# A change to a kernel

A Trainium2 kernel in Tile for eight cores. Each change is traced through the code before it is run; then its result is given, and at the end why.

## The inputs

From the reference program:

~~~python
D_MODEL = 2048
BATCH = 1
SEQ = 256
DEPTH = 1
A_HEADS = 8
A_HEAD_DIM = 128
A_WIDTH = A_HEADS * A_HEAD_DIM
MOBA_BLOCK = 256
MOBA_TOPK = 3
MOBA_Q_CHUNK = 16
ROPE_THETA = 500000.0
ROPE_DIM = A_HEAD_DIM // 4
R_HEADS = 8
R_KEY_DIM = 128
R_VAL_DIM = 128
R_KWIDTH = R_HEADS * R_KEY_DIM
R_VWIDTH = R_HEADS * R_VAL_DIM
R_CHUNK = 64
N_BRANCH = 2
D_FF = 4 * D_MODEL
D_IN = 3 * A_WIDTH + 2 * R_KWIDTH + 2 * R_VWIDTH + N_BRANCH * D_MODEL
EPS = 1e-6
kernel_name = "hybrid_moba_hgrn2_gated_merge_block"
_drawn_inputs = setup_float32
def setup_float32(seed: int = 0) -> dict:
    key = jax.random.key(0)
    ks = jax.random.split(key, 16)
    f32 = jnp.float32
    def nrm(k, shape, fan_in):
        return jax.random.normal(k, shape, f32) * (fan_in ** -0.5)
    def gain(k, shape):
        return 1.0 + 0.02 * jax.random.normal(k, shape, f32)
    return {
        "x": jax.random.normal(ks[0], (BATCH, SEQ, D_MODEL), f32),
        "w_in": nrm(ks[1], (DEPTH, D_MODEL, D_IN), D_MODEL),
        "b_gate": 0.02 * jax.random.normal(ks[2], (DEPTH, N_BRANCH, D_MODEL), f32),
        "attn_norm_g": gain(ks[3], (DEPTH, D_MODEL)),
        "q_norm_g": gain(ks[4], (DEPTH, A_HEAD_DIM)),
        "k_norm_g": gain(ks[5], (DEPTH, A_HEAD_DIM)),
        "hgrn_lb_logits": 0.5 * jax.random.normal(ks[6], (DEPTH + 1, R_KWIDTH), f32),
        "hgrn_out_norm_g": gain(ks[7], (DEPTH, R_VAL_DIM)),
        "w_up_a": nrm(ks[8], (DEPTH, A_WIDTH, D_MODEL), A_WIDTH),
        "w_up_r": nrm(ks[9], (DEPTH, R_VWIDTH, D_MODEL), R_VWIDTH),
        "w_out": nrm(ks[10], (DEPTH, D_MODEL, D_MODEL), D_MODEL),
        "mlp_norm_g": gain(ks[11], (DEPTH, D_MODEL)),
        "w_mlp1": nrm(ks[12], (DEPTH, D_MODEL, D_FF), D_MODEL),
        "w_mlp2": nrm(ks[13], (DEPTH, D_FF, D_MODEL), D_FF),
    }
def setup_float32(seed=0):
    import zlib
    import numpy as np
    out = dict(_drawn_inputs(seed))
    spreads = {}
    factors = {'b_gate': 8.0,
     'attn_norm_g': 7.369,
     'q_norm_g': 8.0,
     'k_norm_g': 8.0,
     'hgrn_lb_logits': 2.976,
     'hgrn_out_norm_g': 31.956,
     'mlp_norm_g': 9.127}
    for name, (base, spread) in spreads.items():
        noise = np.random.default_rng([zlib.crc32(name.encode()), seed]).standard_normal(out[name].shape)
        drawn = base * np.exp(spread * noise) if base else spread * noise
        out[name] = jnp.asarray(drawn.astype(out[name].dtype))
    for name, factor in factors.items():
        out[name] = (out[name] * factor).astype(out[name].dtype)
    return out
def setup_inputs():
    return {k: jnp.asarray(v).astype(jnp.bfloat16) for k, v in setup_float32(0).items()}
~~~

## The kernel

This version passes the check below. Parts that the changes do not touch are left out, as marked.

~~~python
import numpy as np
import concourse.bass as bass
from concourse import mybir
from concourse.libnrt import PhysicalAddress, logical_to_physical_core_id
from concourse.replica_groups import get_dma_mask_from_physical
BF = mybir.dt.bfloat16
F32 = mybir.dt.float32
I8 = mybir.dt.int8
ACT = mybir.ActivationFunctionType
ALU = mybir.AluOpType
AX = mybir.AxisListType
EPS = 1e-6
CORES = ("core_a", "core_b", "hbm")
def input_shard_spec():
    return {
        "w_up_a": (None, None, CORES),
        "w_up_r": (None, None, CORES),
        "w_out": (None, None, CORES),
        "w_mlp1": (None, None, CORES),
        "b_gate": (None, None, CORES),
        "mlp_norm_g": (None, CORES),
        "hgrn_lb_logits": (None, CORES),
    }
P2, P3, P4, P5 = 31.8, 39.0, 45.4, 51.0
P6 = P5 + 16.8
LEVELS = ((23.1, 23.4, 23.75, 24.05, 24.75, 25.05), (23.85, 24.1, 24.5, 24.75, 25.2, 25.52),
          (24.6, 24.95, 25.2, 25.45, 26.3, 28.7421), (25.3, 25.6, 25.62, 25.64, 27.3, 28.7422),
          (25.7, 25.8, 25.82, 25.84, 28.76, 28.9), (26.32, 26.4, 26.42, 26.44, 29.02, 29.06),
          (28.733, 28.745, 28.75, 28.755, 29.07, 29.14), (28.95, 0, 28.97, 0, 29.2, 0))
ON_POOL = (0, 1, 2, 3, 5, 6)
LOADS_C = (19.3, 20.0)
LOADS_GAINS = 21.0
LOADS_G = (22.4, 23.6, 24.45, 24.46)
LOADS_GATE = ((25.9, 27.6), (28.7306, 28.9))
LOADS_UP = (29.18, 29.5)
LOADS_OUT = (36.2, 37.8)
LOADS_W1 = ((40.06, 0, 0, 4), (41.6, 0, 1, 4), (41.7, 0, 2, 4), (44.77, 0, 6, 2), (45.41, 0, 7, 2), (48.39, 1, 0, 4), (50.98, 1, 1, 4), (50.981, 1, 2, 4),
            (50.982, 1, 3, 4), (51.9, 2, 0, 8), (52.1, 2, 1, 8), (52.13, 3, 0, 8), (52.14, 3, 1, 8))
LOADS_W2L = ((53.1, 0, 0), (53.11, 0, 1), (54.1, 1, 0), (54.11, 1, 1), (55.0, 2, 0), (55.1, 2, 1))
FOLD = {(0, 0): 8, (0, 1): 8, (1, 0): 4, (1, 1): 5}
LOADS_W2G = ((69.4, 0, 0), (69.45, 1, 0), (76.2, 0, 1), (78.1, 1, 1))
def _tables():
    pos = np.arange(256, dtype=np.float32)
    inv = (500000.0 ** (-np.arange(0, 32, 2, dtype=np.float32) / 32)).astype(np.float32)
    ang = pos[:, None] * inv[None, :]
    cos = np.cos(ang).astype(np.float32).reshape(2, 128, 16)
    sin = np.sin(ang).astype(np.float32).reshape(2, 128, 16)
    rope = np.concatenate([cos, cos, -sin, sin], axis=2).transpose(1, 0, 2)
    s = np.arange(128)[:, None]
    masks = np.zeros((128, 8, 64), np.int8)
    for l in range(7):
        c = 1 << l
        masks[:, l] = s // c == np.repeat(np.arange(0, 128 // c, 2), c)[None, :]
    return np.ascontiguousarray(rope), masks
def _after(tc, later, first):
    tc.add_manual_dep(
        later.ins, first.ins.name,
        mybir.DependencyInfo(mybir.DependencyClass.Sync, mybir.DependencyReason.DATA),
        reason="a load issued behind an exchange",
    )
def kernel(tc, ins, outs):
    nc = tc.nc
    out = outs[0]
    V, S, G, T = nc.vector, nc.scalar, nc.gpsimd, nc.tensor
    rope_np, masks_np = _tables()
    rope_d = nc.inline_tensor(rope_np)
    masks_d = nc.inline_tensor(masks_np)
    steps = []
    def at(place):
        def add(fn):
            steps.append((place, len(steps), fn))
            return fn
        return add
    last = {}
    def mm(*args, **kw):
        last["pe"] = T.matmul(*args, **kw)
    def paced(place, *loads):
        def run():
            for load in loads:
                _after(tc, load(), last["pe"])
        steps.append((place, len(steps), run))
    def mms(place, calls, each, size=4):
        for i in range(0, len(calls), size):
            def run(part=calls[i:i + size]):
                for args, kw in part:
                    mm(*args(), **kw)
            steps.append((place + i * each, len(steps), run))
    ET = mybir.EngineType
    with tc.manual_schedule(engines={ET.PE, ET.DVE, ET.Activation, ET.Pool, ET.SP}), \
         tc.sbuf_pool(name="cst", bufs=1) as cst, \
         tc.sbuf_pool(name="wts", bufs=1) as wts, \
         tc.sbuf_pool(name="act", bufs=1) as act, \
         tc.sbuf_pool(name="rot", bufs=2) as rot, \
         tc.psum_pool(name="pmm", bufs=4) as pmm, \
         tc.psum_pool(name="psm", bufs=4) as psm:
        def sb(name, shape, dt=BF, pool=None, **kw):
            return (pool or act).tile(shape, dt, name=name, **kw)
        def mm_bank(name, shape):
            return pmm.tile(shape, F32, name=name, tag="mm")
        def sm_bank(name, shape, dt=F32):
            return psm.tile(shape, dt, name=name, tag="sm")
        e1 = [sb(f"e1_{b}", [128, 256]) for b in range(2)]
        r1 = [sb(f"r1_{b}", [128, 8, 256]) for b in range(2)]
        e2 = [sb(f"e2_0", [128, 2, 128]), [sb(f"e2_1{j}", [128, 128]) for j in range(2)]]
        r2 = [[sb(f"r2_0", [128, 8, 2, 128])], [sb(f"r2_1{j}", [128, 8, 128]) for j in range(2)]]
        e3 = [[sb(f"e3_{h}{j}", [128, 128]) for j in range(2)] for h in range(2)]
        r3 = [[sb(f"r3_{h}{j}", [128, 8, 128]) for j in range(2)] for h in range(2)]
        eq = sb("eq", [128, 2], F32)
        rq = sb("rq", [128, 8, 2], F32)
        eu = sb("eu", [128, 2, 256])
        ru = sb("ru", [128, 8, 2, 256])
        r4 = [[sb(f"r4_{h}{c}", [128, 8, 128]) for c in range(2)] for h in range(2)]
        r5 = [[sb(f"r5_{h}{c}", [128, 8, 128]) for c in range(2)] for h in range(2)]
        x1r = sb("x1r", [128, 2, 2, 128])
        rA = sb("rA", [128, 2, 256], F32)
        rB = sb("rB", [128, 2, 258], F32)
        rC = sb("rC", [128, 2, 2, 128])
        shared = [rA, rB, rC] + r1 + r2[0] + r2[1] + r3[0] + r3[1] + [rq, ru, x1r] + r4[0] + r4[1] + r5[0] + r5[1]
        with tc.collective(replica_groups=[list(range(8))], shared_outs=[t[:] for t in shared], sems=len(shared)) as cc:
            sem_of = {id(t): cc.sems[i] for i, t in enumerate(shared)}
            pids = {}
            at(9.2)(lambda: pids.__setitem__("v", nc.vector.partition_id()))
            def pair_swap(dst, src, copy_at, wait_at):
                @at(copy_at)
                def _():
                    own = bass.ds(pids["v"] % 2, 1)
                    V.tensor_copy(dst[:, own], src[:, own])
                at(wait_at)(lambda: cc.wait_inc(sem_of[id(dst)], 16, acquire=[dst[:]]))
            def swap(dst, src):
                for arm in tc.SwitchCoreId([mybir.EngineType.Pool], n=128):
                    me = arm.logical % 2
                    to = PhysicalAddress.from_phys(logical_to_physical_core_id(arm.logical + 1 - 2 * me, arm.node_id_4), node_id=arm.node_id_4)
                    mask = get_dma_mask_from_physical(arm.pa.phys, to.phys)
                    assert mask.bit_count() == 16
                    cc.remote_dma(dst[:, me], src[:, 1 - me], remote_sem=sem_of[id(dst)],
                                  pid=to.pnc, routing_id=to.rid, dma_engine_mask=mask)
            def to_ranks(dst, sends, got):
                for arm in tc.SwitchCoreId([ET.Pool], n=128):
                    rank = arm.logical % 8
                    at_phys = [logical_to_physical_core_id(arm.logical - rank + r, arm.node_id_4) for r in range(8)]
                    for r, d, src in sends(rank):
                        to = PhysicalAddress.from_phys(at_phys[r], node_id=arm.node_id_4)
                        cc.remote_dma(d, src, remote_sem=sem_of[id(dst)], pid=to.pnc, routing_id=to.rid,
                                      dma_engine_mask=get_dma_mask_from_physical(arm.pa.phys, to.phys))
                    n = sum(get_dma_mask_from_physical(at_phys[r], arm.pa.phys).bit_count() for r in got(rank))
                    if n:
                        cc.wait_inc(sem_of[id(dst)], n, acquire=[dst[:]])
            def gather(dst, src, pat="R p a t -> S p R a t"):
                n = cc.remote_dma_broadcast_einops(dst[:], src if isinstance(src, bass.AP) else src[:], remote_sem=sem_of[id(dst)], repeat=pat)
                cc.wait_inc(sem_of[id(dst)], n, acquire=[dst[:]])
            def part(e, h, j):
                return e[h][j][:] if isinstance(e[h], list) else e[h][:, j, :]
            def landed(r, h, k):
                return r[h][k % 2][:, k // 2, :] if len(r[h]) == 2 else r[h][0][:, k // 2, k % 2, :]
            def k_order(r, h):
                return list(range(16)) if len(r[h]) == 1 else list(range(0, 16, 2)) + list(range(1, 16, 2))
            def spread(e, r, h, j):
                if len(r[h]) == 2:
                    gather(r[h][j], e[h][j], "R p t -> S p R t")
                elif j == 1:
                    gather(r[h][0], e[h])
# ... lines 162 to 167 left out
            for c in range(2):
                for h in range(2):
                    nc.sync.dma_start(out=x[h][:, c * 1024:(c + 1) * 1024], in_=ins["x"][0, h * 128:(h + 1) * 128, c * 1024:(c + 1) * 1024])
            pid = nc.sync.partition_id()
            ident = sb("ident", [128, 128], pool=cst)
            G.memset(ident[:], 1.0)
            G.affine_select(out=ident[:], in_=ident[:], compare_op=ALU.is_equal, fill=0.0, base=0, pattern=[[-1, 128]], channel_multiplier=1)
            nc.gpsimd.dma_start(out=vec[16:20, :], in_=ins["b_gate"][0].rearrange("b (k p) -> (b k) p", p=128))
            nc.gpsimd.dma_start(out=vec[20:22, :], in_=ins["hgrn_lb_logits"][:, :])
            nc.gpsimd.dma_start(out=vec[22:23, :], in_=ins["hgrn_out_norm_g"][:, :])
            nc.gpsimd.dma_start(out=vec2[:], in_=ins["mlp_norm_g"][0, :].rearrange("(k p) -> k p", p=128))
            rope = sb("rope", [128, 2, 64], F32, pool=cst)
            identf = sb("identf", [128, 128], F32, pool=cst)
            G.tensor_copy(identf[:], ident[:])
            mhalf = sb("mhalf", [128, 4], F32, pool=cst)
            G.memset(mhalf[:], -0.5)
            ones_b = sb("ones_b", [128, 128], pool=cst)
            G.memset(ones_b[:], 1.0)
            AT = sb("AT", [128, 2, 128])
            G.memset(AT[:], 0.0)
            causal = sb("causal", [128, 128], pool=cst)
            G.memset(causal[:], 0.0)
            G.affine_select(out=causal[:], in_=causal[:], compare_op=ALU.is_ge, fill=-1e30, base=0, pattern=[[-1, 128]], channel_multiplier=1)
            masks = sb("masks", [128, 8, 64], I8, pool=cst)
            diag = sb("diag", [128, 1, 128], I8, pool=cst)
            G.tensor_copy(diag[:, 0, :], ident[:])
            def rsqrt(dst, src, mult, n):
                G.tensor_scalar(dst, src, mult, EPS, ALU.mult, ALU.add)
                G.tensor_tensor(dst, dst, mhalf[:, 0:n], ALU.pow)
            win = ins["w_in"]
            par = pid % 2
            def load_in(dst, col, width, a=0, n=16):
                return nc.sync.dma_start(out=dst[:, a:a + n, :], in_=win[0, a * 128:(a + n) * 128, bass.ds(pid * width + col, width)].rearrange("(k p) c -> p k c", p=128))
            def load_pair(dst, even_col, odd_col, a, n=8):
                c = pid * 128 + even_col + par * (odd_col - 128 - even_col)
                return nc.sync.dma_start(out=dst[:, a * n:(a + 1) * n, :], in_=win[0, a * n * 128:(a + 1) * n * 128, bass.ds(c, 256)].rearrange("(k p) c -> p k c", p=128))
            def load_k(dst, src, a, n=8):
                return nc.sync.dma_start(out=dst[:, a * n:a * n + n, :], in_=src[a * n * 128:(a + 1) * n * 128, :].rearrange("(k p) c -> p k c", p=128))
            wA = sb("wA", [128, 16, 256], pool=wts, tag="w8_0")
            wB = sb("wB", [128, 16, 256], pool=wts, tag="w8_1")
            wC = sb("wC", [128, 16, 256], pool=wts, tag="wig")
            wG = sb("wG", [128, 16, 128], pool=wts)
            wg = [sb(f"wg{b}", [128, 16, 256], pool=wts, tag=f"w8_{2 + b}") for b in range(2)]
            for a in range(4):
                load_pair(wA, 4096, 3072, a, 4)
            for a in range(2):
                load_pair(wB, 0, 1024, a)
            gains = sb("gains", [128, 2, 128], pool=cst)
            def load_gain(j, name):
                return nc.sync.dma_start(out=gains[:, j, :], in_=ins[name][0:1, :].to_broadcast([128, 128]))
            nc.sync.dma_start(out=rope[:], in_=rope_d[:, :, :])
            nc.sync.dma_start(out=masks[:], in_=masks_d[:, :, :])
            load_gain(0, "q_norm_g")
            xo = sb("xo", [128, 2, 256])
            xq = sb("xq", [128, 2, 2, 128])
            wupt = sb("wupt", [128, 2, 8, 256], pool=wts, tag="wup")
            wo = sb("wo", [128, 16, 256], pool=wts)
            w1 = [sb(f"w1_{i}", [128, 16, 256], pool=wts) for i in range(2)]
            up_names = ("w_up_a", "w_up_r")
            def load_up(b):
                return nc.sync.dma_start(out=wupt[:, b], in_=ins[up_names[b]][0].rearrange("(k p) c -> p k c", p=128))
            def load_w1(i, a, n):
                return load_k(w1[i], ins["w_mlp1"][0, :, i * 256:(i + 1) * 256], a, n)
            for a in range(2):
                paced(LOADS_C[a], lambda a=a: load_pair(wC, 5120, 2048, a))
            for q in range(4):
                paced(LOADS_G[q], lambda q=q: load_in(wG, 6144, 128, q * 4, 4))
            for b in range(2):
                for a in range(2):
                    paced(LOADS_GATE[b][a], lambda b=b, a=a: load_in(wg[1 - b], (9216, 7168)[b], 256, a * 8, 8))
            for b in range(2):
                paced(LOADS_UP[b], lambda b=b: load_up(b))
                paced(LOADS_OUT[b], lambda b=b: load_k(wo, ins["w_out"][0], b))
            @at(P2 + 2.9)
            def _():
                pid_s = nc.scalar.partition_id()
                for h in range(2):
                    S.copy(xo[:, h, :], x[h][:, bass.ds(pid_s * 256, 256)])
            @at(P2 + 3)
            def _():
                pid_s = nc.scalar.partition_id()
                for c in range(2):
                    for h in range(2):
                        S.copy(xq[:, c, h], x[h][:, bass.ds(pid_s * 128 + c * 1024, 128)])
            def _():
                pwm = mm_bank("pwm", [128, 256])
                for i in range(14):
                    T.matmul(pwm[:], warm[:, 0:128], warm[:], start=True, stop=True)
            at(9.1)(_)
            banks = {}
            col = sb("col", [128, 32], F32, pool=cst)
            @at(12.3)
            def _():
                pv = sm_bank("pv", [128, 16], BF)
                T.transpose(pv[:], vec[0:16, :], ident[0:16, 0:16])
                V.tensor_copy(col[:, 0:16], pv[:])
            hT = sb("hT", [128, 16, 256])
            ss = sb("ss", [128, 2, 2], F32)
            rs = sb("rs", [128, 2], F32)
            rsh = sb("rsh", [128, 2], F32)
            rs2 = sb("rs2", [128, 2], F32)
            junk = [sb(f"junk{i}", [128, 1032 if i == 1 else 1024], tag=f"j{i}")[:, 0:1024] for i in range(4)]
            hT_place = {(0, 0): 12.7, (0, 1): 13.4, (1, 0): 14.2, (1, 1): 15.0}
            def turn(c, h):
                m = 5 if c == 0 else 6
                k0 = c * 8
                pt = sm_bank("pt", [128, m, 128], BF)
                pu = pmm.tile([128, 8 - m, 128], BF, name="pt2", tag="mm")
                for k in range(8):
                    T.transpose(pt[:, k, :] if k < m else pu[:, k - m, :], x[h][:, (k0 + k) * 128:(k0 + k + 1) * 128], ident[:])
                V.tensor_tensor(hT[:, k0:k0 + m, h * 128:(h + 1) * 128], pt[:],
                                col[:, k0:k0 + m].unsqueeze(2).to_broadcast([128, m, 128]), ALU.mult)
                for k in range(m, 8):
                    S.activation(hT[:, k0 + k, h * 128:(h + 1) * 128], pu[:, k - m, :], ACT.Copy, scale=col[:, k0 + k:k0 + k + 1])
            for (c, h), p in hT_place.items():
                at(p)(lambda c=c, h=h: turn(c, h))
            @at(11.6)
            def _():
                for h in range(2):
                    S.activation(junk[h], x[h][:, 0:1024], ACT.Square, accum_out=ss[:, h, 0:1])
            dg = sb("dg", [128, 2, 2, 128], tag="tgt10")
            @at(16.5)
            def _():
                S.activation(junk[2], x[0][:, 1024:2048], ACT.Square, accum_out=ss[:, 0, 1:2])
                V.scalar_tensor_tensor(junk[3], x[1][:, 1024:2048], 1.0, x[1][:, 1024:2048], ALU.mult, ALU.mult, accum_out=ss[:, 1, 1:2])
                G.tensor_tensor(rs[:], ss[:, :, 0], ss[:, :, 1], ALU.add)
                rsqrt(rs[:], rs[:], 1.0 / 2048, 2)
            @at(19.0)
            def _():
                for h in range(2):
                    V.tensor_scalar(dg[:, 0, h, :], identf[:], rs[:, h:h + 1], None, ALU.mult)
                for h in range(2):
                    V.scalar_tensor_tensor(dg[:, 1, h, :], identf[:], rs[:, h:h + 1], dg[:, 0, h, :], ALU.mult, ALU.subtract)
                G.tensor_scalar(rsh[:], rs[:], 0.5, 0.0, ALU.mult, ALU.add)
                G.tensor_tensor(rs2[:], rs[:], rs[:], ALU.mult)
                G.tensor_scalar(rs2[:], rs2[:], 1.0 / 128, 0.0, ALU.mult, ALU.add)
            RB = sb("RB", [128, 256], F32)
            @at(20.57)
            def _():
                prb = sm_bank("prb", [128, 2, 128])
                for i in range(2):
                    T.matmul(prb[:], ones_b[:], dg[:, i], start=(i == 0), stop=(i == 1))
                S.copy(RB[:], prb[:].rearrange("p h t -> p (h t)"))
            hb = sb("hb", [128, 4], F32, pool=cst)
            lb = sb("lb", [128, 4], F32, pool=cst)
            paced(LOADS_GAINS, lambda: load_gain(1, "k_norm_g"))
            @at(19.45)
            def _():
                pv2 = sm_bank("pv2", [128, 23], BF)
                T.transpose(pv2[:], vec[:], ident[0:23, 0:23])
                banks["pv2"] = pv2
            @at(19.9)
            def _():
                V.tensor_copy(col[:, 16:23], banks["pv2"][:, 16:23])
                V.tensor_tensor(lb[:, 3:4], col[:, 20:21], col[:, 21:22], ALU.subtract)
                S.activation(lb[:, 3:4], lb[:, 3:4], ACT.Tanh, scale=0.5)
                V.tensor_scalar(hb[:], col[:, 16:20], 0.5, None, ALU.mult)
                V.tensor_scalar(lb[:, 0:1], lb[:, 3:4], 0.25, 0.75, ALU.mult, ALU.add)
                V.tensor_scalar(lb[:, 1:2], lb[:, 3:4], -0.25, 0.25, ALU.mult, ALU.add)
                V.tensor_scalar(lb[:, 2:3], lb[:, 3:4], 0.25, -0.25, ALU.mult, ALU.add)
            mg = sb("mg", [128, 2], F32, pool=cst)
            mgh = sb("mgh", [128, 2], F32, pool=cst)
            @at(33.5)
            def _():
                pv3 = sm_bank("pv3", [128, 2], BF)
                T.transpose(pv3[:], vec2[:], ident[0:2, 0:2])
                V.tensor_copy(mg[:], pv3[:])
                V.tensor_scalar(mgh[:], mg[:], 0.5, None, ALU.mult)
            def proj_calls(w, c0, ps, t0=0, n=256, ks=range(16)):
                return [((lambda k=k: (ps(), w[:, k, c0:c0 + 128], hT[:, k, t0:t0 + n])), dict(start=(k == 0), stop=(k == 15))) for k in ks]
            def tok_calls(w, ps, h):
                return [((lambda k=k: (ps(), hT[:, k, h * 128:(h + 1) * 128], w[:, k, :])), dict(start=(k == 0), stop=(k == 15))) for k in range(16)]
            def open_bank(place, key, shape):
                at(place)(lambda: banks.__setitem__(key, mm_bank(key, shape)))
            def bank(key):
                return lambda: banks[key][:]
            sA = sb("sA", [128, 2, 256], F32, tag="j0")
            sB = sb("sB", [128, 2, 258], F32, tag="j1")
            sC = sb("sC", [128, 2, 2, 128], tag="j2")
            for a in range(2):
                open_bank(15.4, f"pA{a}", [128, 256])
                mms(15.5 + a * 1.05, proj_calls(wA, a * 128, bank(f"pA{a}"), ks=range(8)), 0.131)
                mms(17.6 + a * 1.05, proj_calls(wA, a * 128, bank(f"pA{a}"), ks=range(8, 16)), 0.131)
                @at(18.4 + a * 1.05)
                def _(a=a):
                    S.copy(sA[:, a, :], banks[f"pA{a}"][:])
            @at(19.6)
            def _():
                swap(rA, sA)
            pair_swap(rA, sA, 20.5, 21.39)
            for h in range(2):
                open_bank(19.45 + h * 2.65, f"pB{h}", [128, 2, 128])
                mms(19.5 + h * 2.65, tok_calls(wB, bank(f"pB{h}"), h), 0.135)
                def evac(h=h):
                    pB = banks[f"pB{h}"]
                    dst = sB[:, :, h * 128:(h + 1) * 128]
                    S.copy(dst, pB[:])
                    for a in range(2):
                        jk = sb("jk", [128, 128], pool=rot)
                        if h == 0 or a == 0:
                            S.activation(jk[:], pB[:, a, :], ACT.Square, accum_out=sB[:, a, 256 + h:257 + h])
                        else:
                            V.scalar_tensor_tensor(jk[:], pB[:, a, :], 1.0, sB[:, a, h * 128:(h + 1) * 128], ALU.mult, ALU.mult, accum_out=sB[:, a, 256 + h:257 + h])
                at((22.7, 24.45)[h])(evac)
            @at(24.46)
            def _():
                swap(rB, sB)
            pair_swap(rB, sB, 24.97, 25.53)
            for h in range(2):
                open_bank(24.35 + h * 2.65, f"pC{h}", [128, 2, 128])
                mms(24.4 + h * 2.65, tok_calls(wC, bank(f"pC{h}"), h), 0.14)
                @at((26.7, 28.7325)[h])
                def _(h=h):
                    S.activation(sC[:, :, h, :], banks[f"pC{h}"][:], ACT.Copy, scale=rs[:, h:h + 1])
            @at(28.734)
            def _():
                swap(rC, sC)
            pair_swap(rC, sC, 29.061, 29.44)
            tg = sb("tg", [128, 2, 128], F32)
            gg = sb("gg", [128, 2, 128], F32)
            for h in range(2):
                open_bank((28.7304, 28.79)[h], f"pG{h}", [128, 128])
                for i, call in enumerate(tok_calls(wG, bank(f"pG{h}"), h)):
                    mms(((28.7305, 28.7308, 28.732, 28.77), (28.8, 28.81, 29.03, 29.08))[h][i // 4], [call], 0)
                @at((29.15, 29.21)[h])
                def _(h=h):
                    S.activation(tg[:, h, :], banks[f"pG{h}"][:], ACT.Tanh, scale=rsh[:, h:h + 1])
                @at(30.3 + h * 0.01)
                def _(h=h):
                    V.tensor_scalar(gg[:, h, :], tg[:, h, :], 1.0, None, ALU.add)
            f = sb("f", [128, 256], F32)
            KS = sb("KS", [128, 256], F32)
            Q = sb("Q", [128, 256], F32)
            QP = sb("QP", [128, 256], F32)
            tq = sb("tq", [128, 256], F32, tag="tgt11")
            tf = sb("tf", [128, 256], F32, tag="tgt00")
            QKd = sb("QKd", [128, 2, 256])
            tots = sb("tots", [128, 256], F32, tag="tgt01")
            AT7 = sb("AT7", [128, 128])
            @at(21.4)
            def _():
                V.tensor_tensor(rA[:, 0, :], rA[:, 0, :], RB[:], ALU.mult)
                S.activation(tf[:], rA[:, 0, :], ACT.Tanh, scale=0.5)
                V.tensor_tensor(rA[:, 1, :], rA[:, 1, :], RB[:], ALU.mult)
                S.activation(tq[:], rA[:, 1, :], ACT.Tanh, scale=0.5)
                G.tensor_scalar(KS[:], tf[:], lb[:, 2:3], lb[:, 1:2], ALU.mult, ALU.add)
                V.tensor_scalar(f[:], tf[:], lb[:, 1:2], lb[:, 0:1], ALU.mult, ALU.add)
                V.scalar_tensor_tensor(Q[:], tq[:], 1.0, rA[:, 1, :], ALU.add, ALU.mult)
                V.tensor_tensor(QP[:], Q[:], f[:], ALU.mult)
                G.tensor_copy(QKd[:, 0, :], Q[:])
            @at(22.9)
            def _():
                G.tensor_scalar(QKd[:, 1, :], tf[:], lb[:, 2:3], lb[:, 1:2], ALU.mult, ALU.add)
            @at(25.0)
            def _():
                pd = sm_bank("pd", [128, 2, 128])
                for h in range(2):
                    T.matmul(pd[:, h, :], QKd[:, 1, h * 128:(h + 1) * 128], QKd[:, 0, h * 128:(h + 1) * 128], start=True, stop=True)
                banks["pd"] = pd
            at(28.742)(lambda: V.copy_predicated(AT[:], diag[:].to_broadcast([128, 2, 128]), banks["pd"][:]))
            def tot(l):
                if l == 0:
                    return f[:].rearrange("p (b w) -> p b w", w=2)
                n = 256 >> l
                o = 256 - 2 * n
                return tots[:, o:o + n].rearrange("p (b w) -> p b w", w=2)
            def v4(t, c):
                return t[:].rearrange("p (b w c) -> p b w c", w=2, c=c)
            def level(l, cK, gK, cQ, gQ, prod, merge):
                c = 1 << l
                nb = 128 // c
                X = {}
                @at(cK)
                def _():
                    X[0] = sb("X", [128, 256], pool=rot, tag="X", bufs=6)
                    S.copy(v4(X[0], c)[:, :, 0, :], v4(KS, c)[:, :, 0, :])
                at(cQ)(lambda: S.copy(v4(X[0], c)[:, :, 1, :], v4(QP, c)[:, :, 1, :]))
                @at(prod)
                def _():
                    if l == 7:
                        p = sm_bank("pa7", [128, 128])
                        T.matmul(p[:], X[0][:, 0:128], X[0][:, 128:256], start=True, stop=True)
                        S.copy(AT7[:], p[:])
                        return
                    p = sm_bank("pa", [128, 2, 64])
                    for h in range(2):
                        T.matmul(p[:, h, :], X[0][:, h * 128:(h + 1) * 128],
                                 X[0][:, h * 128:(h + 1) * 128].rearrange("p (b w c) -> p b w c", w=2, c=c)[:, :, 1, :], start=True, stop=True)
                    X[1] = p
                if l == 7:
                    return
                @at(gK)
                def _():
                    t = tot(l)
                    V.tensor_tensor(v4(KS, c)[:, :, 0, :], v4(KS, c)[:, :, 0, :], t[:, :, 1:2].to_broadcast([128, nb, c]), ALU.mult)
                    if l < 6:
                        V.tensor_tensor(tot(l + 1).rearrange("p b w -> p (b w)"), t[:, :, 0], t[:, :, 1], ALU.mult)
                @at(gQ)
                def _():
                    E = G if l in ON_POOL else V
                    E.tensor_tensor(v4(QP, c)[:, :, 1, :], v4(QP, c)[:, :, 1, :], tot(l)[:, :, 0:1].to_broadcast([128, nb, c]), ALU.mult)
                def hi(ap):
                    return ap.rearrange("p h (b w c) -> p h b w c", w=2, c=c)[:, :, :, 1, :]
                at(merge)(lambda: V.copy_predicated(
                    hi(AT[:]), masks[:, l:l + 1, :].to_broadcast([128, 2, 64]).rearrange("p h (b c) -> p h b c", c=c),
                    X[1][:].rearrange("p h (b c) -> p h b c", c=c)))
            for l, place in enumerate(LEVELS):
                level(l, *place)
            scale = 128 ** -0.5
            qg = sb("qg", [128, 2, 2, 128], F32)
            rqk = sb("rqk", [128, 2, 2], F32)
# ... lines 479 to 484 left out
            def _():
                V.tensor_tensor(qg[:], rB[:, :, 0:256].rearrange("p j (h d) -> p j h d", h=2), gains[:, 0:2, :].unsqueeze(2).to_broadcast([128, 2, 2, 128]), ALU.mult)
            def tab(lo, n):
                return rope[:, :, lo:lo + n].unsqueeze(1).to_broadcast([128, 2, 2, n])
            for j_ in (1, 0):
                @at(25.54 if j_ else 26.45)
                def _(j=j_):
                    E = V if j else G
                    E.tensor_tensor(rqk[:, j, :], rB[:, j, 256:258], rs2[:], ALU.mult)
                    E.tensor_scalar(rqk[:, j, :], rqk[:, j, :], 1.0, EPS, ALU.mult, ALU.add)
                @at(25.645 if j_ else 26.451)
                def _(j=j_):
                    G.tensor_tensor(rqk[:, j, :], rqk[:, j, :], mhalf[:, 0:2], ALU.pow)
                    if j == 0:
                        G.tensor_tensor(rqk[:, j, :], rqk[:, j, :], rs[:], ALU.mult)
                        G.tensor_scalar(sqr[:], rqk[:, 0, :], scale, 0.0, ALU.mult, ALU.add)
            @at(25.75)
            def _():
                V.tensor_tensor(ra[:], qg[:, :, :, 0:32], tab(0, 32), ALU.mult)
                V.tensor_tensor(rb[:, :, :, 0:16], qg[:, :, :, 16:32], tab(32, 16), ALU.mult)
                V.tensor_tensor(rb[:, :, :, 16:32], qg[:, :, :, 0:16], tab(48, 16), ALU.mult)
            at(25.85)(lambda: V.tensor_tensor(qg[:, :, :, 0:32], ra[:], rb[:], ALU.add))
            @at(28.731)
            def _():
                pq = mm_bank("pq", [128, 256])
                for h in range(2):
                    T.transpose(pq[:, h * 128:(h + 1) * 128], qg[:, 0, h, :], identf[:])
                V.tensor_copy(qkT[:, 0, :], pq[:])
            @at(26.3)
            def _():
                for h in range(2):
                    V.tensor_scalar(qg[:, 1, h, :], qg[:, 1, h, :], rqk[:, 1, h:h + 1], rs[:, h:h + 1], ALU.mult, ALU.mult)
            @at(28.735)
            def _():
                pk = banks["pk"] = mm_bank("pk", [128, 256])
                for h in range(2):
                    T.transpose(pk[:, h * 128:(h + 1) * 128], qg[:, 1, h, :], identf[:])
# ... lines 522 to 525 left out
            for h in range(2):
                n = 128 * (h + 1)
                @at(28.95 + 0.05 * h)
                def _(h=h, n=n):
                    sc = sm_bank("sc", [128, 256])
                    banks[f"sc{h}"] = sc
                    T.matmul(sc[:, 0:n], qkT[:, 0, h * 128:(h + 1) * 128], qkT[:, 1, 0:n], start=True, stop=False, skip_group_check=True)
                    T.matmul(sc[:, n - 128:n], ident[:], causal[:], start=False, stop=True, skip_group_check=True)
                @at(28.955 + 0.05 * h)
                def _(h=h, n=n):
                    sc = banks[f"sc{h}"]
                    V.tensor_reduce(mx[:, h:h + 1], sc[:, 0:n], AX.X, ALU.max)
                    V.scalar_tensor_tensor(nsq[:, h:h + 1], mx[:, h:h + 1], -1.0, sqr[:, h:h + 1], ALU.mult, ALU.mult)
                    S.activation(pr[:, h, 0:n], sc[:, 0:n], ACT.Exp, bias=nsq[:, h:h + 1], scale=sqr[:, h:h + 1], accum_out=ls[:, h:h + 1])
                @at(29.061 + 0.002 * h)
                def _(h=h, n=n):
                    V.reciprocal(ls[:, h:h + 1], ls[:, h:h + 1])
                    V.tensor_scalar(pr[:, h, 0:n], pr[:, h, 0:n], ls[:, h:h + 1], None, ALU.mult)
            prT = sb("prT", [128, 3, 128], tag="prT")
            @at(29.45)
            def _():
                pp = sm_bank("pp", [128, 3, 128], BF)
                T.transpose(pp[:, 0, :], pr[:, 0, 0:128], ident[:])
                T.transpose(pp[:, 1, :], pr[:, 1, 0:128], ident[:])
                T.transpose(pp[:, 2, :], pr[:, 1, 128:256], ident[:])
                V.tensor_copy(prT[:], pp[:])
            @at(29.7)
            def _():
                po = sm_bank("po", [128, 2, 128])
                T.matmul(po[:, 0, :], rC[:, 1, 0, :], prT[:, 0, :], start=True, stop=True)
                T.matmul(po[:, 1, :], rC[:, 1, 0, :], prT[:, 1, :], start=True, stop=False)
                T.matmul(po[:, 1, :], rC[:, 1, 1, :], prT[:, 2, :], start=False, stop=True)
                banks["po"] = po
            at(29.95)(lambda: S.copy(e1[0][:], banks["po"][:].rearrange("p h t -> p (h t)")))
# ... lines 560 to 563 left out
            def _():
                por = sm_bank("por", [128, 2, 128])
                banks["por"] = por
                T.matmul(por[:, 0, :], AT[:, 0, :], rC[:, 0, 0, :], start=True, stop=True)
                T.matmul(por[:, 1, :], AT[:, 1, :], rC[:, 0, 1, :], start=True, stop=False)
                T.matmul(por[:, 1, :], AT7[:], rC[:, 0, 0, :], start=False, stop=True)
            @at(29.9)
            def _():
                por = banks["por"]
                for h in range(2):
                    jk2 = sb("jk2", [128, 128], pool=rot)
                    S.activation(jk2[:], por[:, h, :], ACT.Square, scale=0.5, accum_out=so[:, h:h + 1])
                V.tensor_scalar(ro[:], so[:], 16.0 / 128, 16.0 * EPS, ALU.mult, ALU.add)
                G.tensor_tensor(ro[:], ro[:], mhalf[:, 0:2], ALU.pow)
            @at(30.55)
            def _():
                for h in range(2):
                    V.scalar_tensor_tensor(orn[:, h, :], banks["por"][:, h, :], ro[:, h:h + 1], gg[:, h, :], ALU.mult, ALU.mult)
            @at(35.3)
            def _():
                pot = sm_bank("pot", [128, 2, 128], BF)
                for h in range(2):
                    T.transpose(pot[:, h, :], orn[:, h, :], ident[:])
                V.tensor_scalar(e1[1][:], pot[:].rearrange("p h t -> p (h t)"), col[:, 22:23], None, ALU.mult)
                gather(r1[1], e1[1], "R p t -> S p R t")
            @at(29.96)
            def _():
                gather(r1[0], e1[0], "R p t -> S p R t")
            tgt = {}
            def gate(place, h, b, cuts=None):
                ts = slice(h * 128, (h + 1) * 128)
                key = f"pgt{h}{b}"
                open_bank(cuts[0] - 0.01 if cuts else place - 0.01, key, [128, 2, 128])
                for j in range(2):
                    if cuts:
                        calls = proj_calls(wg[b], j * 128, (lambda j=j: banks[key][:, j, :]), h * 128, 128)
                        for i in range(4):
                            mms(cuts[4 * j + i], calls[4 * i:4 * i + 4], 0)
                        continue
                    mms(place + 1.05 * j, proj_calls(wg[b], j * 128, (lambda j=j: banks[key][:, j, :]), h * 128, 128), 0.066)
                @at(place + 2.15)
                def _():
                    gs = sb("gs", [128, 2, 128], F32, pool=rot)
                    V.tensor_tensor(gs[:], banks[key][:], RB[:, ts].unsqueeze(1).to_broadcast([128, 2, 128]), ALU.mult)
                    t = tgt[h, b] = sb(f"tgt{h}{b}", [128, 2, 128], F32, tag=f"tgt{h}{b}")
                    for j in range(2):
                        S.activation(t[:, j, :], gs[:, j, :], ACT.Tanh, bias=hb[:, 2 * b + j:2 * b + j + 1], scale=0.5)
            gate(P2, 0, 1, (29.18, 29.3, 29.44, 29.445, 29.65, 29.66, 31.0, 31.1))
            gate(P2 + 2.1, 0, 0)
            gate(P2 + 4.2, 1, 0)
            gate(P3 + 2.0, 1, 1)
            def up_merge(place, h):
                ts = slice(h * 128, (h + 1) * 128)
                m = {}
                def branch(b, j):
                    mb = m[b, j] = sb(f"mb{b}{j}", [128, 128], F32, pool=rot, tag=f"mb{b}{j}", bufs=1)
                    pu = mm_bank("pu", [128, 128])
                    for k in range(8):
                        mm(pu[:], wupt[:, b, k, j * 128:(j + 1) * 128], r1[b][:, k, ts], start=(k == 0), stop=(k == 7))
                    V.scalar_tensor_tensor(mb[:], tgt[h, b][:, j, :], 1.0, pu[:], ALU.add, ALU.mult)
                    if (1, j) in m and (0, j) in m:
                        V.tensor_tensor(part(e2, h, j), m[0, j][:], m[1, j][:], ALU.add)
                order = ((0, 0), (0, 1), (1, 0), (1, 1)) if h == 0 else ((0, 0), (1, 0), (0, 1), (1, 1))
                for i, (b, j) in enumerate(order):
                    at(place + 0.525 * i)(lambda b=b, j=j: branch(b, j))
                for j in range(2):
                    at(place + (1.1 if h == 1 and j == 0 else 2.1))(lambda j=j: spread(e2, r2, h, j))
            up_merge(P3, 0)
            up_merge(P3 + 4.2, 1)
            xoTm = sb("xoTm", [128, 2, 256], F32)
            @at(P3 + 5.2)
            def _():
                pxo = sm_bank("pxo", [128, 2, 256], BF)
                for h in range(2):
                    for j in range(2):
                        T.transpose(pxo[:, j, h * 128:(h + 1) * 128], xo[:, h, j * 128:(j + 1) * 128], ident[:])
                for j in range(2):
                    S.activation(xoTm[:, j, :], pxo[:, j, :], ACT.Copy, scale=mg[:, j:j + 1])
            d1T = sb("d1T", [128, 2, 256], tag="j0")
            def out_proj(place, h):
                ts = slice(h * 128, (h + 1) * 128)
                pw = {}
                ks = k_order(r2, h)
                def run(j):
                    pw[j] = mm_bank("pw", [128, 128])
                    for k in ks:
                        mm(pw[j][:], wo[:, k, j * 128:(j + 1) * 128], landed(r2, h, k), start=(k == ks[0]), stop=(k == ks[-1]))
                    V.scalar_tensor_tensor(part(e3, h, j), pw[j][:], mgh[:, j:j + 1], xoTm[:, j, ts], ALU.mult, ALU.add)
                at(place)(lambda: run(0))
                at(place + 1.05)(lambda: run(1))
                for j in range(2):
                    at(place + 1.06 + 0.95 * j)(lambda j=j: spread(e3, r3, h, j))
                @at(place + 2.05)
                def _():
                    for j in range(2):
                        V.tensor_scalar(d1T[:, j, ts], pw[j][:], 0.5, None, ALU.mult)
            out_proj(P4, 0)
            out_proj(P4 + 3.0, 1)
            w1 += [sb(f"w1_{i}", [128, 16, 256], pool=wts, tag=t) for i, t in ((2, "w8_1"), (3, "wig"))]
            w2l = [sb(f"w2l_{i}", [128, 2, 2048], pool=wts, tag=t) for i, t in enumerate(("w8_0", "w8_2", "w8_3"))]
            w2g = sb("w2g", [128, 2, 2, 8, 128], pool=wts, tag="wup")
            def load_w2l(i, a):
                return nc.sync.dma_start(out=w2l[i][:, a, :], in_=ins["w_mlp2"][0, bass.ds(pid * 1024 + 256 + i * 256 + a * 128, 128), :])
            def load_w2g(f, c):
                return nc.sync.dma_start(
                    out=w2g[:, f, c],
                    in_=ins["w_mlp2"][0, :, bass.ds(pid * 128 + c * 1024, 128)].rearrange("(r f p) q -> f p r q", f=8, p=128)[f])
            for p, i, a, n in LOADS_W1:
                paced(p, lambda i=i, a=a, n=n: load_w1(i, a, n))
            for p, i, a in LOADS_W2L:
                paced(p, lambda i=i, a=a: load_w2l(i, a))
            for p, f_, c in LOADS_W2G:
                paced(p, lambda f_=f_, c=c: load_w2g(f_, c))
# ... lines 677 to 681 left out
            def _():
                px1 = sm_bank("px1", [128, 2, 2, 128], BF)
                for j in range(2):
                    for h in range(2):
                        T.transpose(px1[:, j, h, :], d1T[:, j, h * 128:(h + 1) * 128], ident[:])
                S.copy(d1[:], px1[:])
                for h in range(2):
                    V.tensor_tensor(x1[:, h], d1[:, :, h], xo[:, h, :].rearrange("p (j c) -> p j c", j=2), ALU.add)
                    sq = sb("sq", [128, 256], F32, pool=rot, tag="sq", bufs=1)
                    S.activation(sq[:], x1[:, h].rearrange("p j c -> p (j c)"), ACT.Square, accum_out=eq[:, h:h + 1])
                gather(rq, eq, "R p a -> S p R a")
                to_ranks(x1r, lambda s: [((2 * s + j) % 8, x1r[:, s // 4], d1[:, j]) for j in range(2)],
                         lambda r: (r // 2, r // 2 + 4))
            @at(P6 + 5.0)
            def _():
                V.tensor_reduce(r2s[:], rq[:].rearrange("p r h -> p h r"), AX.X, ALU.add)
                V.tensor_scalar(r2s[:], r2s[:], 1.0 / 2048, EPS, ALU.mult, ALU.add)
                V.reciprocal(r2s[:], r2s[:])
                V.tensor_tensor(x1q[:], x1r[:], xq[:], ALU.add)
            ul = sb("ul", [128, 6, 256])
            def up_calls(f, h, ps):
                ks = k_order(r3, h) if f < 2 else list(range(16))
                return [((lambda k=k: (ps(), w1[f // 2][:, k, (f % 2) * 128:(f % 2) * 128 + 128], landed(r3, h, k))),
                         dict(start=(k == ks[0]), stop=(k == ks[-1]))) for k in ks]
            def relu2(dst, ps, n):
                ur = sb(f"ur{n}", [128, n], F32, pool=rot)
                S.activation(ur[:], ps, ACT.Relu)
                V.tensor_tensor(dst, ur[:], ur[:], ALU.mult)
            def half_tile(place, f, h):
                key = f"pm{f}{h}"
                open_bank(place - 0.01, key, [128, 128])
                mms(place, up_calls(f, h, bank(key)), 0.065)
                dst = eu[:, f, :] if f < 2 else ul[:, f - 2, :]
                at(place + 1.04)(lambda: relu2(dst[:, h * 128:(h + 1) * 128], banks[key][:], 128))
            def full_tile(place, f):
                key = f"pm{f}"
                open_bank(place - 0.01, key, [128, 2, 128])
                for h in range(2):
                    mms(place + 1.05 * h, up_calls(f, h, (lambda h=h: banks[key][:, h, :])), 0.065)
                at(place + 2.09)(lambda: relu2(ul[:, f - 2, :], banks[key][:].rearrange("p h t -> p (h t)"), 256))
# ... lines 722 to 727 left out
            def _():
                _after(tc, G.memset(hold[:], 0.0), last["pe"])
                gather(ru, eu)
            e4 = [sb(f"e4_{h}", [128, 2048], tag=f"xe{h}") for h in range(2)]
            def down_local(g, h, n):
                if g == 0:
                    banks["pn", h, n] = (sm_bank if h else mm_bank)("pn", [128, 512])
                pn = banks["pn", h, n]
                for f in (2 * g, 2 * g + 1):
                    mm(pn[:], ul[:, f, h * 128:(h + 1) * 128], w2l[g][:, f % 2, n * 512:(n + 1) * 512], start=(f == 0), stop=(f == 5))
                if g < 2:
                    return
                if n % 2 == 0 or h == 1:
                    S.copy(e4[h][:, n * 512:(n + 1) * 512], pn[:])
                else:
                    V.tensor_copy(e4[h][:, n * 512:(n + 1) * 512], pn[:])
            def alltoall(h, c):
                dst, sem = r4[h][c], sem_of[id(r4[h][c])]
                inc = cc.remote_dma_broadcast_einops(dst[:], e4[h][:, c * 1024:(c + 1) * 1024], remote_sem=sem, rearrange="R p (S q) -> S p R q")
                cc.wait_inc(sem, inc, acquire=[dst[:]])
            for i, (g, h) in enumerate(((0, 0), (0, 1), (1, 0), (2, 0), (1, 1), (2, 1))):
                for n in range(4):
# ... lines 750 to 756 left out
            def down_shared(h, c):
                pz = banks["pz", h, c] = mm_bank("pz", [128, 128])
                n = FOLD[h, c]
                for i in range(16):
                    mm(pz[:], ru[:, i % 8, i // 8, h * 128:(h + 1) * 128], w2g[:, i // 8, c, i % 8, :], start=(i == 0), stop=(i == 15 and n == 8))
            def add_slots(h, c):
                pz, n = banks["pz", h, c], FOLD[h, c]
                for r in range(n, 8):
                    mm(pz[:], ident[:], r4[h][c][:, r, :], start=False, stop=(r == 7))
            reds = {}
            def fold(h, c):
                red = reds[h, c] = sb(f"red{c}", [128, 128], F32, pool=rot, tag=f"mb0{c}", bufs=1)
                V.tensor_reduce(red[:], r4[h][c][:, 0:FOLD[h, c]].rearrange("p r q -> p q r"), AX.X, ALU.add)
            def add_x1(h, c):
                V.scalar_tensor_tensor(xf[:, h, c], reds[h, c][:], r2s[:, h:h + 1], x1q[:, c, h], ALU.mult, ALU.add)
            def finish(h, c):
                V.scalar_tensor_tensor(e5[h][:, c], banks["pz", h, c][:], r2s[:, h:h + 1], xf[:, h, c], ALU.mult, ALU.add)
            pieces = ((0, 0), (0, 1), (1, 0), (1, 1))
            def collect():
                for arm in tc.SwitchCoreId([ET.Pool], n=128):
                    rank = arm.logical % 8
                    at_phys = [logical_to_physical_core_id(arm.logical - rank + r, arm.node_id_4) for r in range(8)]
                    to = PhysicalAddress.from_phys(at_phys[0], node_id=arm.node_id_4)
                    for h, c in pieces:
                        cc.remote_dma(r5[h][c][:, rank, :], e5[h][:, c], remote_sem=sem_of[id(r5[h][c])], pid=to.pnc, routing_id=to.rid,
                                      dma_engine_mask=get_dma_mask_from_physical(arm.pa.phys, to.phys))
                    if rank == 0:
                        n = sum(get_dma_mask_from_physical(p, to.phys).bit_count() for p in at_phys)
                        for h, c in pieces:
                            cc.wait_inc(sem_of[id(r5[h][c])], n, acquire=[r5[h][c][:]])
            def store():
                for arm in tc.SwitchCoreId([ET.SP, ET.Activation], n=128):
                    if arm.logical % 8 == 0:
                        for h, c in pieces:
                            (nc.sync, nc.scalar)[c].dma_start(out=out[0, h * 128:(h + 1) * 128, c * 1024:(c + 1) * 1024], in_=r5[h][c][:].rearrange("p r q -> p (r q)"))
# ... lines 792 to 807 left out
~~~

## The check

Each version is built for the chip and then run in the instruction-level simulator with its race detector on. The run must end, and the outputs must be finite and agree with the reference within bounds. A version can fail by a data race, a semaphore race, a deadlock, NaN or inf, wrong values, a read of memory that it has not written, or a refusal by the build. The simulator fills memory that was never written with NaN and refuses most reads of bytes that still belong to an earlier tile. Tile gives a tile its slot at its first write; tiles of one tag take their slots in the order in which the code first writes them, while other ready work may be reordered; a deadlock over slots is found when the kernel is built.

## Change 1, to the kernel above

~~~diff
--- before.py
+++ after.py
@@ -30,7 +30,7 @@
 ON_POOL = (0, 1, 2, 3, 5, 6)
 LOADS_C = (19.3, 20.0)
 LOADS_GAINS = 21.0
-LOADS_G = (22.4, 23.6, 24.45, 24.46)
+LOADS_G = (22.4, 22.9, 23.6, 23.86)
 LOADS_GATE = ((25.9, 27.6), (28.7306, 28.9))
 LOADS_UP = (29.18, 29.5)
 LOADS_OUT = (36.2, 37.8)
@@ -115,11 +115,13 @@
         rA = sb("rA", [128, 2, 256], F32)
         rB = sb("rB", [128, 2, 258], F32)
         rC = sb("rC", [128, 2, 2, 128])
-        shared = [rA, rB, rC] + r1 + r2[0] + r2[1] + r3[0] + r3[1] + [rq, ru, x1r] + r4[0] + r4[1] + r5[0] + r5[1]
+        rG = sb("rG", [128, 2, 2, 128])
+        shared = [rA, rB, rC, rG] + r1 + r2[0] + r2[1] + r3[0] + r3[1] + [rq, ru, x1r] + r4[0] + r4[1] + r5[0] + r5[1]
         with tc.collective(replica_groups=[list(range(8))], shared_outs=[t[:] for t in shared], sems=len(shared)) as cc:
             sem_of = {id(t): cc.sems[i] for i, t in enumerate(shared)}
             pids = {}
             at(9.2)(lambda: pids.__setitem__("v", nc.vector.partition_id()))
+            at(9.2)(lambda: pids.__setitem__("pe", nc.tensor.partition_id() % 2 * 8))
             def pair_swap(dst, src, copy_at, wait_at):
                 @at(copy_at)
                 def _():
@@ -201,12 +203,14 @@
             def load_pair(dst, even_col, odd_col, a, n=8):
                 c = pid * 128 + even_col + par * (odd_col - 128 - even_col)
                 return nc.sync.dma_start(out=dst[:, a * n:(a + 1) * n, :], in_=win[0, a * n * 128:(a + 1) * n * 128, bass.ds(c, 256)].rearrange("(k p) c -> p k c", p=128))
+            def load_half(dst, col, a, n):
+                return nc.sync.dma_start(out=dst[:, a:a + n, :], in_=win[0, bass.ds(par * 1024 + a * 128, n * 128), bass.ds(pid * 128 - par * 128 + col, 256)].rearrange("(k p) c -> p k c", p=128))
             def load_k(dst, src, a, n=8):
                 return nc.sync.dma_start(out=dst[:, a * n:a * n + n, :], in_=src[a * n * 128:(a + 1) * n * 128, :].rearrange("(k p) c -> p k c", p=128))
             wA = sb("wA", [128, 16, 256], pool=wts, tag="w8_0")
             wB = sb("wB", [128, 16, 256], pool=wts, tag="w8_1")
             wC = sb("wC", [128, 16, 256], pool=wts, tag="wig")
-            wG = sb("wG", [128, 16, 128], pool=wts)
+            wG = sb("wG", [128, 8, 256], pool=wts)
             wg = [sb(f"wg{b}", [128, 16, 256], pool=wts, tag=f"w8_{2 + b}") for b in range(2)]
             for a in range(4):
                 load_pair(wA, 4096, 3072, a, 4)
@@ -231,7 +235,7 @@
             for a in range(2):
                 paced(LOADS_C[a], lambda a=a: load_pair(wC, 5120, 2048, a))
             for q in range(4):
-                paced(LOADS_G[q], lambda q=q: load_in(wG, 6144, 128, q * 4, 4))
+                paced(LOADS_G[q], lambda q=q: load_half(wG, 6144, q * 2, 2))
             for b in range(2):
                 for a in range(2):
                     paced(LOADS_GATE[b][a], lambda b=b, a=a: load_in(wg[1 - b], (9216, 7168)[b], 256, a * 8, 8))
@@ -385,16 +389,24 @@
             pair_swap(rC, sC, 29.061, 29.44)
             tg = sb("tg", [128, 2, 128], F32)
             gg = sb("gg", [128, 2, 128], F32)
+            sG = sb("sG", [128, 2, 2, 128])
+            def half_mm(h, k):
+                lhsT = hT[:, bass.ds(pids["pe"] + k, 1), h * 128:(h + 1) * 128].rearrange("p a t -> p (a t)")
+                mm(banks[f"pG{h}"][:], lhsT, wG[:, k, :].rearrange("p (a c) -> p a c", a=2), start=(k == 0), stop=(k == 7))
             for h in range(2):
-                open_bank((28.7304, 28.79)[h], f"pG{h}", [128, 128])
-                for i, call in enumerate(tok_calls(wG, bank(f"pG{h}"), h)):
-                    mms(((28.7305, 28.7308, 28.732, 28.77), (28.8, 28.81, 29.03, 29.08))[h][i // 4], [call], 0)
-                @at((29.15, 29.21)[h])
+                open_bank((28.7304, 28.79)[h], f"pG{h}", [128, 2, 128])
+                for k in range(8):
+                    at(((28.7305, 28.7308, 28.732, 28.77), (28.8, 28.81, 29.03, 29.08))[h][k // 2])(lambda h=h, k=k: half_mm(h, k))
+                @at((29.06, 29.145)[h])
                 def _(h=h):
-                    S.activation(tg[:, h, :], banks[f"pG{h}"][:], ACT.Tanh, scale=rsh[:, h:h + 1])
-                @at(30.3 + h * 0.01)
-                def _(h=h):
-                    V.tensor_scalar(gg[:, h, :], tg[:, h, :], 1.0, None, ALU.add)
+                    S.activation(sG[:, :, h, :], banks[f"pG{h}"][:], ACT.Copy, scale=rsh[:, h:h + 1])
+            at(29.146)(lambda: swap(rG, sG))
+            pair_swap(rG, sG, 29.46, 29.75)
+            @at(29.9)
+            def _():
+                V.tensor_tensor(tg[:], rG[:, 0], rG[:, 1], ALU.add)
+                S.activation(tg[:], tg[:], ACT.Tanh)
+                V.tensor_scalar(gg[:], tg[:], 1.0, None, ALU.add)
             f = sb("f", [128, 256], F32)
             KS = sb("KS", [128, 256], F32)
             Q = sb("Q", [128, 256], F32)
~~~

### Trace

1. The hunks, in order.
- `LOADS_G` becomes `(22.4, 22.9, 23.6, 23.86)`: the places of the four wG loads on SP.
- New tile `rG` [128,2,2,128] bf16 enters `shared`, so there is one more semaphore.
- `pids["pe"]` is a PE register value, `partition_id() % 2 * 8`.
- New `load_half`; wG changes from [128,16,128] to [128,8,256]; the paced loads call `load_half`.
- The pG section: banks become [128,2,128], `half_mm` reads hT at a register offset, and new tile `sG` is evacuated, swapped into `rG`, summed and passed through Tanh; gg is written at 29.9 instead of 30.3 and 30.31.

2. What is computed? Before, one core took 16 k-tiles for its own 128 columns. Now it takes 8 k-tiles for 256 columns. For pid 5, par = 1. The rows start at 1024 + a*128, with a = 0, 2, 4, 6 and n = 2: 1024..1279, 1280..1535, 1536..1791, 1792..2047. The columns start at 5*128 - 128 + 6144 = 6656, 256 wide, which are those of ranks 4 and 5. For pid 4 the rows are 0..1023 and the columns the same. The largest column end is 768 + 6144 + 256 = 7168, inside D_IN = 11264. w_in is not in `input_shard_spec`, so all rows are present. Even a loose bound with par and pid taken separately stays inside, at 7296.

3. Does hT match those rows? `hT[:, bass.ds(pids["pe"] + k, 1), ...]` takes k-tiles 0..7 for even ranks and 8..15 for odd ones. wG[:, k] holds row tile par*8 + k. First trip k = 0, rank 5: hT tile 8 against rows 1024..1151. Middle k = 4: tile 12 against 1536..1663. Last k = 7: tile 15 against 1920..2047. They agree. `%` and `*` associate to the left, giving 0 or 8.

4. Operand shapes: lhsT [128,1,128] is flattened to [128,128] with unit step; rhs is [128,2,128]; the output is [128,2,128] fp32 = 1024 bytes, within one 2 KiB bank. The partition start of lhsT is fixed and only the free offset lies in a register. The Trainium skill says that an operand takes its partitions from dim 0 alone, which this keeps. Offsets are multiples of 128 elements, so alignment holds. `at(9.2)` fills `pids["pe"]` long before 28.7305. The Trainium skill does not say whether the weight operand may have a register start; it treats register-held starts of engine operands as a normal form. A small doubt is left.

5. Accumulation: start at k = 0, stop at k = 7. The places use `[h][k // 2]`, so h = 0 runs k = 0,1 at 28.7305, k = 2,3 at 28.7308, then 28.732 and 28.77. Start therefore comes first and stop last, on one queue. h = 1 has its own bank, opened at 28.79, so the two groups never share a zero region.

6. Could the "mm" slots deadlock? First writes run pC1, pG0 (28.7305), pq (28.731), pk (28.735), pG1 (28.8), pgt01 (29.18). pG1 can reuse the slot of pC1, which is drained at 28.7325. pgt01 follows the pG0 evacuation, now at 29.06, where it used to be 29.15. pG0 and pG1 are released earlier than before, and for their data their evacuations need only rsh (19.0) and PE work up to 29.08. No cycle forms.

7. The exchange. `swap(rG, sG)` sends `src[:, 1 - me]` into the peer's `dst[:, me]`. Rank 5 (me = 1) sends sG[:,0], its partial for rank 4's columns, into rank 4's rG[:,1]. Rank 4 copies its own sG[:,0] into rG[:,0]. So rG[:,0] + rG[:,1] on rank 4 is rows 0..1023 plus rows 1024..2047 of rank 4's columns. Rank 5 mirrors it.

8. Does the local copy at 29.46 race with the remote write? The copy uses slot `pids["v"] % 2`, the remote write the other slot. The bytes are disjoint and rG has no other tenant. sG is complete by the evacuations at 29.06 and 29.145, and swap is placed at 29.146; the tile dependency S to Pool orders the read. sG is not written again.

9. Semaphore: `sems=len(shared)` grows with the list, and `sem_of` maps by index. The swap asserts 16 engines in the mask and the wait is for 16, so one DMA meets one full count. The semaphore belongs to rG alone, so no other increment can meet this wait.

10. Can the wait at 29.75 block something a peer needs? Every core issues its rG send at 29.146, before its wait. The send needs PE, S and local data; the rC wait at 29.44 comes after it. The gather of e1[0] at 29.96 comes after the wait, but the peer's rG send does not depend on that gather. No cross-core cycle.

11. Consumers. At 29.9, `V.tensor_tensor(tg[:], rG[:, 0], rG[:, 1], ALU.add)` reads two SBUF inputs starting at partition 0, then S applies Tanh in place, then V writes gg. The step is added before the por step with the same place, so S does the Tanh first and then the Squares; neither feeds back. The reader of gg is at 30.55, after this write. The acquire on the whole rG and the copy's tile dependency cover both slots.

12. Values: each partial is scaled by rsh = rs/2 and rounded to bf16; the sum goes to fp32 and the Tanh has scale 1. Formerly Tanh had scale rsh on the full sum. The two agree up to bf16 rounding of two partials, about 0.4 % each, smoothed by tanh. rC travels in bf16 likewise.

13. Loads: the wG loads now start no later than before. wG has no shared tag, so no earlier reader must finish. Four pieces fill k = 0..7 (a = 0, 2, 4, 6, two tiles each), so nothing is read unwritten. `load_in` is still used by the gates.

14. Space: wG stays 4096 bytes per partition; rG and sG add 1024 each. Printed tiles plus rough guesses for the unseen ones come near the roughly 208 KiB that the Trainium skill gives as usable, but several allocations stand in lines left out and many share tags, so the total cannot be formed.

15. Weighing: algebra, indices, slots and counts all close. The riskiest new access is the remote write into `rG` beside the local copy; the slot index `bass.ds(pids["v"] % 2, 1)` against `dst[:, me]` closes it, with the 16-count wait before the sum. What remains is a build refusal, from the register-offset weight operand or from 2 KiB more SBUF. The forecast is a pass.

Verdict before the run: it passes the check (chance of passing: 80 in 100).

### Result

The version passed the check.

## Why change 1 passed

A near version read memory that it had not written, or went out of bounds:

~~~text
concourse.bass_interp.WorkerFailure: Worker process crashed during simulation: 1 (exit code 1), 2 (exit code 1), 3 (exit code 1), 4 (exit code 1), 5 (exit code 1), 6 (exit code 1), 7 (exit code 1), 8 (exit code 1)
Worker 1 raised RuntimeError: Attempt to read data for sbuf tensor sG_234 (id: 89) accessed memory that's partially uninitialized
(The other workers' errors are in this exception's `raised`, and on stderr.)
~~~

From that version to this one:

~~~diff
--- before.py
+++ after.py
@@ -398,5 +398,5 @@
                 for k in range(8):
                     at(((28.7305, 28.7308, 28.732, 28.77), (28.8, 28.81, 29.03, 29.08))[h][k // 2])(lambda h=h, k=k: half_mm(h, k))
-                @at((29.15, 29.145)[h])
+                @at((29.06, 29.145)[h])
                 def _(h=h):
                     S.activation(sG[:, :, h, :], banks[f"pG{h}"][:], ACT.Copy, scale=rsh[:, h:h + 1])
~~~

The easiest place to break is the order between filling `sG` and sending it. `swap(rG, sG)` sends `src[:, 1 - me]`, a [128,2,128] slice that spans both token halves h, so both evacuations `S.activation(sG[:, :, h, :], ...)` must be traced before it. They sit at 29.06 and 29.145, the swap at 29.146.

The near version has `@at((29.15, 29.145)[h])`: h = 1 is written before the send, h = 0 only at 29.15, after it. The send then reads `sG[:, 1 - me, 0, :]` with no earlier writer. Its message names that tile: "sbuf tensor sG_234 ... partially uninitialized", which fits one half written and the other not. Eight workers crashed, as every core runs the same places.

The rule, from the code, is that `steps.append((place, len(steps), fn))` keys each step by place; the lines that run the steps are left out, but in code order both evacuations stand before the swap in either version, so a fault that comes and goes with one changed place shows that the steps are issued by place. A tile dependency can only order a read behind a write that was traced earlier.

The earlier place suits the producer too: the last h = 0 matmuls are at 28.77, before 29.06, and the last h = 1 ones at 29.08, before 29.145.

On arrival, the peer fills `dst[:, me]` with the sender's me, while the local copy fills the core's own slot, and the 16-count acquires `rG` before the sum.

The trace in hindsight. The forecast was right. Step 8 decided it: "sG is complete by the evacuations at 29.06 and 29.145, and swap is placed at 29.146", the very order the near version breaks. Step 15 nevertheless ranked the remote write into `rG` as the riskiest access; the near run shows the local read of `sG` was a real one. The pass settles the build doubts of steps 4 and 14: the register-offset weight operand and the 2 KiB more SBUF (1024 bytes each for `rG` and `sG`) were accepted. The behaviour of that operand on a chip is not run. The space total in step 14, and the reliance on place order in steps 6, 8 and 11, rested partly on left-out lines.

To carry over. When a schedule keyed by places gains an exchange of a tile filled in several pieces, compare the place of every piece's write, for each loop index, with the place of the send that reads them all.
